# Second and third RMS norms: token-row scaling moved from GpSimd to VectorE, reading the row from PSUM, with the mixer's modulation pieces started later

A Trainium2 kernel in raw Bass, reviewed for correctness before it was run.

## The reference

~~~python
import math
import jax, jax.numpy as jnp
from jax import lax
import numpy as np
D_MODEL = 2048
BATCH = 1
SEQ = 256
DEPTH = 1
CHUNK = 64
EPS = 1e-6
N_MOD = 9
D_FF = 5632
SSD_D_INNER = 2048
SSD_HEAD_DIM = 64
SSD_HEADS = SSD_D_INNER // SSD_HEAD_DIM
SSD_GROUPS = 8
SSD_STATE = 128
SSD_CONV = 4
SSD_XBC = SSD_D_INNER + 2 * SSD_GROUPS * SSD_STATE
ATT_HEADS = 16
ATT_KV_HEADS = 4
ATT_HEAD_DIM = 128
ATT_WIDTH = ATT_HEADS * ATT_HEAD_DIM
ATT_KV_WIDTH = ATT_KV_HEADS * ATT_HEAD_DIM
IDX_HEADS = 16
IDX_HEAD_DIM = 64
TOPK_MAX = 256
Q_BLOCK = 128
ALIBI_MAX_BIAS = 8.0
N_BRANCH = 2
IN_SPLITS = (SSD_D_INNER, SSD_XBC, SSD_HEADS, ATT_WIDTH, ATT_KV_WIDTH, ATT_KV_WIDTH,
             IDX_HEADS * IDX_HEAD_DIM, IDX_HEAD_DIM, IDX_HEADS, N_BRANCH * D_MODEL)
D_IN_PROJ = sum(IN_SPLITS)
kernel_name = 'hybrid_ssd_dsa_macaron_block'
def _rms(x, w):
    xf = x.astype(jnp.float32)
    y = xf * lax.rsqrt(jnp.mean(xf * xf, axis=-1, keepdims=True) + EPS)
    return (y * w.astype(jnp.float32)).astype(x.dtype)
def _modulate(x, shift, scale):
    return x * (1 + scale[:, None, :]) + shift[:, None, :]
def _swiglu(x, w1, w3, w2):
    return (jax.nn.silu(x @ w1) * (x @ w3)) @ w2
def _split_cols(u):
    outs, off = [], 0
    for n in IN_SPLITS:
        outs.append(u[..., off:off + n])
        off += n
    return outs
def _causal_dwconv(x, w, b):
    k, ch = w.shape
    y = lax.conv_general_dilated(x, w[:, None, :].astype(x.dtype), window_strides=(1,),
                                 padding=[(k - 1, 0)], dimension_numbers=('NWC', 'WIO', 'NWC'),
                                 feature_group_count=ch)
    return y + b
def _ssd_scan(xdt, dta, bm, cm):
    b, L, G, R, P = xdt.shape
    N = bm.shape[-1]
    nc = L // CHUNK
    def to_chunks(a):
        return jnp.moveaxis(a.reshape(b, nc, CHUNK, *a.shape[2:]), 1, 0)
    causal = jnp.tril(jnp.ones((CHUNK, CHUNK), bool))[None, :, :, None, None]
    def step(state, inp):
        xc, ac, bc, cc = inp
        acum = jnp.cumsum(ac, axis=1)
        seg = acum[:, :, None] - acum[:, None, :]
        decay = jnp.exp(jnp.where(causal, seg, -jnp.inf))
        cb = jnp.einsum('btgn,bsgn->btsg', cc, bc)
        y_diag = jnp.einsum('btsg,btsgr,bsgrp->btgrp', cb, decay, xc)
        y_off = jnp.einsum('btgn,bgrpn,btgr->btgrp', cc, state, jnp.exp(acum))
        a_last = acum[:, -1]
        w_s = jnp.exp(a_last[:, None] - acum)
        new_state = state * jnp.exp(a_last)[..., None, None] + jnp.einsum(
            'bsgn,bsgr,bsgrp->bgrpn', bc, w_s, xc)
        return new_state.astype(jnp.float32), (y_diag + y_off).astype(jnp.float32)
    state0 = jnp.zeros((b, G, R, P, N), jnp.float32)
    xs = (to_chunks(xdt), to_chunks(dta), to_chunks(bm), to_chunks(cm))
    _, ys = lax.scan(step, state0, xs)
    return jnp.moveaxis(ys, 0, 1).reshape(b, L, G, R, P).astype(xdt.dtype)
def _ssd_branch(z, xbc, dt_raw, conv_w, conv_b, dt_bias, a_log, d_skip, norm_w):
    b, L, _ = z.shape
    R = SSD_HEADS // SSD_GROUPS
    xbc = jax.nn.silu(_causal_dwconv(xbc, conv_w, conv_b))
    xs = xbc[..., :SSD_D_INNER].reshape(b, L, SSD_GROUPS, R, SSD_HEAD_DIM)
    bm = xbc[..., SSD_D_INNER:SSD_D_INNER + SSD_GROUPS * SSD_STATE].reshape(b, L, SSD_GROUPS, SSD_STATE)
    cm = xbc[..., SSD_D_INNER + SSD_GROUPS * SSD_STATE:].reshape(b, L, SSD_GROUPS, SSD_STATE)
    dt = jax.nn.softplus((dt_raw + dt_bias).astype(jnp.float32)).reshape(b, L, SSD_GROUPS, R)
    a = -jnp.exp(a_log.astype(jnp.float32)).reshape(SSD_GROUPS, R)
    y = _ssd_scan(xs * dt[..., None].astype(xs.dtype), dt * a, bm, cm)
    y = y + d_skip.reshape(SSD_GROUPS, R)[:, :, None] * xs
    y = y.reshape(b, L, SSD_D_INNER) * jax.nn.silu(z)
    y = _rms(y.reshape(b, L, SSD_GROUPS, SSD_D_INNER // SSD_GROUPS),
             norm_w.reshape(SSD_GROUPS, SSD_D_INNER // SSD_GROUPS))
    return y.reshape(b, L, SSD_D_INNER)
def _alibi_slopes():
    h = jnp.arange(1, ATT_HEADS + 1, dtype=jnp.float32)
    return jnp.exp2(-ALIBI_MAX_BIAS * h / ATT_HEADS)
def _dsa_branch(q, k, v, q_idx, k_idx, w_idx, positions, q_norm_w, k_norm_w):
    b, L, _ = q.shape
    rq = ATT_HEADS // ATT_KV_HEADS
    top_k = min(TOPK_MAX, L // 4)
    q = _rms(q.reshape(b, L, ATT_HEADS, ATT_HEAD_DIM), q_norm_w).reshape(b, L, ATT_KV_HEADS, rq, ATT_HEAD_DIM)
    k = _rms(k.reshape(b, L, ATT_KV_HEADS, ATT_HEAD_DIM), k_norm_w)
    v = v.reshape(b, L, ATT_KV_HEADS, ATT_HEAD_DIM)
    q_idx = q_idx.reshape(b, L, IDX_HEADS, IDX_HEAD_DIM)
    key_chunk = positions // CHUNK
    slopes = _alibi_slopes().reshape(ATT_KV_HEADS, rq)
    idx_scale = (IDX_HEAD_DIM * IDX_HEADS) ** -0.5
    att_scale = ATT_HEAD_DIM ** -0.5
    nblk = L // Q_BLOCK
    gather = jax.vmap(lambda arr, ix: arr[ix])
    def blocks(a):
        return jnp.moveaxis(a.reshape(b, nblk, Q_BLOCK, *a.shape[2:]), 1, 0)
    def one_block(inp):
        qb, qib, wb, pb = inp
        qchunk = pb // CHUNK
        rel = jax.nn.relu(jnp.einsum('bthd,bsd->bths', qib, k_idx))
        score = jnp.einsum('bths,bth->bts', rel, wb).astype(jnp.float32) * idx_scale
        admissible = key_chunk[:, None, :] <= qchunk[:, :, None]
        score = jnp.where(admissible, score, -jnp.inf)
        _, sel = lax.top_k(score, top_k)
        k_sel = gather(k, sel)
        v_sel = gather(v, sel)
        p_sel = gather(positions, sel)
        valid = (p_sel // CHUNK) <= qchunk[..., None]
        dist = jnp.abs(pb[..., None] - p_sel).astype(jnp.float32)
        logits = jnp.einsum('btgrd,btkgd->btgrk', qb, k_sel).astype(jnp.float32) * att_scale
        logits = logits - slopes[None, None, :, :, None] * dist[:, :, None, None, :]
        logits = jnp.where(valid[:, :, None, None, :], logits, -jnp.inf)
        probs = jax.nn.softmax(logits, axis=-1).astype(v.dtype)
        return jnp.einsum('btgrk,btkgd->btgrd', probs, v_sel)
    out = lax.map(one_block, (blocks(q), blocks(q_idx), blocks(w_idx), blocks(positions)))
    return jnp.moveaxis(out, 0, 1).reshape(b, L, ATT_WIDTH)
def _mixer(hn, positions, w_in, conv_w, conv_b, dt_bias, a_log, d_skip, ssd_norm,
           q_norm_w, k_norm_w, w_br_ssd, w_br_att, w_out):
    b, L, _ = hn.shape
    u = hn @ w_in
    z, xbc, dt_raw, q, k, v, q_idx, k_idx, w_idx, gate_logits = _split_cols(u)
    y_ssd = _ssd_branch(z, xbc, dt_raw, conv_w, conv_b, dt_bias, a_log, d_skip, ssd_norm)
    y_att = _dsa_branch(q, k, v, q_idx, k_idx, w_idx, positions, q_norm_w, k_norm_w)
    g = jax.nn.sigmoid(gate_logits).reshape(b, L, N_BRANCH, D_MODEL)
    merged = g[:, :, 0] * (y_ssd @ w_br_ssd) + g[:, :, 1] * (y_att @ w_br_att)
    return merged @ w_out
def setup_inputs(seed: int = 0) -> dict:
    key = jax.random.key(seed)
    ks = jax.random.split(key, 32)
    f32 = jnp.float32
    def nrm(k, shape, fan_in, gain=1.0):
        return jax.random.normal(k, shape, f32) * (gain * fan_in ** -0.5)
    def gain(k, shape):
        return 1.0 + 0.02 * jax.random.normal(k, shape, f32)
    x = jax.random.normal(ks[0], (BATCH, SEQ, D_MODEL), f32)
    c = jax.random.normal(ks[1], (BATCH, D_MODEL), f32)
    start = jax.random.randint(ks[2], (BATCH, 1), 0, 8, jnp.int32) * CHUNK
    positions = (start + jnp.arange(SEQ, dtype=jnp.int32)[None, :]).astype(jnp.int32)
    dt0 = jnp.exp(jax.random.uniform(ks[3], (DEPTH, SSD_HEADS), f32, math.log(1e-3), math.log(1e-1)))
    return {
        'x': x,
        'c': c,
        'positions': positions,
        'w_ada': nrm(ks[4], (DEPTH, D_MODEL, N_MOD * D_MODEL), D_MODEL, 0.5),
        'b_ada': 0.01 * jax.random.normal(ks[5], (DEPTH, N_MOD * D_MODEL), f32),
        'norm_ffn1': gain(ks[6], (DEPTH, D_MODEL)),
        'ffn1_w1': nrm(ks[7], (DEPTH, D_MODEL, D_FF), D_MODEL),
        'ffn1_w3': nrm(ks[8], (DEPTH, D_MODEL, D_FF), D_MODEL),
        'ffn1_w2': nrm(ks[9], (DEPTH, D_FF, D_MODEL), D_FF),
        'norm_mix': gain(ks[10], (DEPTH, D_MODEL)),
        'w_in': nrm(ks[11], (DEPTH, D_MODEL, D_IN_PROJ), D_MODEL),
        'ssd_conv_w': nrm(ks[12], (DEPTH, SSD_CONV, SSD_XBC), SSD_CONV),
        'ssd_conv_b': 0.01 * jax.random.normal(ks[13], (DEPTH, SSD_XBC), f32),
        'ssd_dt_bias': dt0 + jnp.log(-jnp.expm1(-dt0)),
        'ssd_a_log': jnp.log(jax.random.uniform(ks[14], (DEPTH, SSD_HEADS), f32, 1.0, 16.0)),
        'ssd_d': gain(ks[15], (DEPTH, SSD_HEADS)),
        'ssd_norm': gain(ks[16], (DEPTH, SSD_D_INNER)),
        'q_norm': gain(ks[17], (DEPTH, ATT_HEAD_DIM)),
        'k_norm': gain(ks[18], (DEPTH, ATT_HEAD_DIM)),
        'w_br_ssd': nrm(ks[19], (DEPTH, SSD_D_INNER, D_MODEL), SSD_D_INNER),
        'w_br_att': nrm(ks[20], (DEPTH, ATT_WIDTH, D_MODEL), ATT_WIDTH),
        'w_out': nrm(ks[21], (DEPTH, D_MODEL, D_MODEL), D_MODEL),
        'norm_ffn2': gain(ks[22], (DEPTH, D_MODEL)),
        'ffn2_w1': nrm(ks[23], (DEPTH, D_MODEL, D_FF), D_MODEL),
        'ffn2_w3': nrm(ks[24], (DEPTH, D_MODEL, D_FF), D_MODEL),
        'ffn2_w2': nrm(ks[25], (DEPTH, D_FF, D_MODEL), D_FF),
    }
def reference(x, c, positions, w_ada, b_ada, norm_ffn1, ffn1_w1, ffn1_w3, ffn1_w2, norm_mix, w_in,
              ssd_conv_w, ssd_conv_b, ssd_dt_bias, ssd_a_log, ssd_d, ssd_norm, q_norm, k_norm,
              w_br_ssd, w_br_att, w_out, norm_ffn2, ffn2_w1, ffn2_w3, ffn2_w2):
    h = x
    c_act = jax.nn.silu(c)
    for l in range(DEPTH):
        mod = c_act @ w_ada[l] + b_ada[l]
        sh1, sc1, g1, sh2, sc2, g2, sh3, sc3, g3 = jnp.split(mod, N_MOD, axis=-1)
        hn = _modulate(_rms(h, norm_ffn1[l]), sh1, sc1)
        h = h + 0.5 * g1[:, None, :] * _swiglu(hn, ffn1_w1[l], ffn1_w3[l], ffn1_w2[l])
        hn = _modulate(_rms(h, norm_mix[l]), sh2, sc2)
        h = h + g2[:, None, :] * _mixer(hn, positions, w_in[l], ssd_conv_w[l], ssd_conv_b[l],
                                        ssd_dt_bias[l], ssd_a_log[l], ssd_d[l], ssd_norm[l],
                                        q_norm[l], k_norm[l], w_br_ssd[l], w_br_att[l], w_out[l])
        hn = _modulate(_rms(h, norm_ffn2[l]), sh3, sc3)
        h = h + 0.5 * g3[:, None, :] * _swiglu(hn, ffn2_w1[l], ffn2_w3[l], ffn2_w2[l])
    return h
_drawn_inputs = setup_inputs
def setup_inputs(seed=0):
    import zlib
    import numpy as np
    out = dict(_drawn_inputs(seed))
    spreads = {}
    factors = {'b_ada': 4.66,
     'norm_ffn1': 8.0,
     'norm_mix': 4.638,
     'ssd_conv_b': 64.0,
     'ssd_d': 64.0,
     'ssd_norm': 64.0,
     'q_norm': 23.807,
     'k_norm': 24.474,
     'norm_ffn2': 22.068}
    for name, (base, spread) in spreads.items():
        noise = np.random.default_rng([zlib.crc32(name.encode()), seed]).standard_normal(out[name].shape)
        drawn = base * np.exp(spread * noise) if base else spread * noise
        out[name] = __import__('jax').numpy.asarray(drawn.astype(out[name].dtype))
    for name, factor in factors.items():
        out[name] = (out[name] * factor).astype(out[name].dtype)
    return out
~~~

## The kernel before

This version passed the check below.

Parts that the change does not touch are left out, as marked.

~~~python
from contextlib import ExitStack
import numpy as np
import concourse.bass as bass
from concourse import mybir
F32 = mybir.dt.float32
F32R = mybir.dt.float32r
I32 = mybir.dt.int32
ALU = mybir.AluOpType
ACT = mybir.ActivationFunctionType
AX = mybir.AxisListType
P = 128
T = 256
HALF = T // P
D = 2048
KT = D // P
FF = 5632
NB = 512
FBLK = FF // NB
QB = D // NB
UNIT = 2 * NB
UPB = KT // 2
RAW = 4
SPLIT = 4
LAG = 3
EPS = 1e-6
CHUNK = 64
N_MOD = 9
ADA_COLS = 1024
ADA_RING = 4
ADA_DEEP = 8
N_ADA = N_MOD * D // ADA_COLS
ADA_FIRST = 4
ADA_SHARE = (1, 4, 7)
N_SHARE = len(ADA_SHARE)
ADA_PEELED = (0, 2)
ADA_TRIP = 2
FOLD = 32
FOLD_COLS = 256
LOOP_FROM = (4, 2)
TRIPS = tuple((FBLK - 1 - o) // 2 for o in LOOP_FROM)
ADA_MIX = ADA_FIRST + ADA_PEELED[0] + ADA_TRIP * TRIPS[0]
ADA_MIXED = 3
ADA_MERGE = ADA_MIX + ADA_MIXED
ADA_FFN2 = ADA_MERGE + QB - 1
SSD_H = 32
GROUPS = 8
# ... lines 47 to 58 left out
HEADS = 16
KVH = 4
HD = 128
IDX_H = 16
TOPK = min(256, T // 4)
NEG = -1.0e30
TAKEN = -3.0e38
MASKED = 1.0e30
# ... lines 67 to 80 left out
def build(nc, x, c, positions, w_ada, b_ada, norm_ffn1, ffn1_w1, ffn1_w3, ffn1_w2, norm_mix, w_in,
# ... lines 82 to 92 left out
    KB = 1024
# ... lines 94 to 173 left out
    PADW = T + 4
    padded = place("padded", at_y, [2, 4, PADW])
    conv = place("conv", at_y + 9 * KB, [4, T])
    decay = place("decay", at_y, [3, 4, P])
    cb = place("cb", at_y + 6 * KB, [3, P])
    xdt = place("xdt", at_y + 8 * KB, [HALF, 4, 64])
    yg = place("yg", at_y + 10 * KB, [HALF, T])
    yg2 = place("yg2", at_y + 12 * KB, [HALF, T])
    qT = place("qT", at_y, [4, T])
    probs = place("probs", at_y + 4 * KB, [2, HALF, T])
    pT = place("pT", at_y + 8 * KB, [2, 2, T])
    sg0 = place("sg0", at_h, [HALF, NB])
    sg1 = place("sg1", at_h + 4 * KB, [HALF, NB])
    kT = place("kT", at_h + 8 * KB, [KVH, T])
    vt = place("vt", at_h + 12 * KB, [HALF, NB])
    qn = place("qn", at_temp, [HALF, NB])
    sq = place("sq", at_temp + 4 * KB, [HALF, NB])
    dist = place("dist", at_temp + 8 * KB, [HALF, T])
    score = place("score", at_temp + 10 * KB, [HALF, T])
    banned = place("banned", at_temp + 12 * KB, [HALF, T])
    rel = place("rel", at_temp + 14 * KB, [2, HALF, T])
    mT_hi = place("mT_hi", at_temp, [4, T], F32R)
    mT_lo = place("mT_lo", at_temp + 4 * KB, [4, T], F32R)
    gate_ffn = place("gate_ffn", at_temp + 44 * KB, [QB, NB])
    rstd_row = place("rstd_row", at_temp + 52 * KB, [T])
    gate_rows = place("gate_rows", at_temp + 53 * KB, [P])
    gate_mix = place("gate_mix", at_temp + 8 * KB, [QB, NB])
    gates = (gate_ffn, gate_mix, gate_ffn)
    kept_far = place("kept_far", at_temp + 68 * KB, [4, HALF, NB])
    kept_near = place("kept_near", at_temp + 44 * KB, [2, HALF, NB])
    gate_dram = nc.dram_tensor("gate_rows", (3, KT, P), F32).ap()
    h_dram = nc.dram_tensor("h_spill", (P, HALF, D), F32).ap()
    psum = ctx.enter_context(nc.psum_tensor("psum", [P, 8, NB], F32))
    def sem(name):
        return ctx.enter_context(nc.semaphore(name))
    raw_in = [sem(f"raw_in{k}") for k in range(RAW)]
    hi_ready = sem("hi_ready")
    split_ready = sem("split_ready")
    unit_done = sem("unit_done")
    first_in = [sem(f"first_in{k}") for k in range(ADA_DEEP)]
    ada_in = [sem(f"ada_in{k}") for k in range(ADA_RING)]
    ada_used = sem("ada_used")
    ada_taken = sem("ada_taken")
    part_kept = sem("part_kept")
    part_added = sem("part_added")
    fold_w_ready = sem("fold_w_ready")
    fold_step = sem("fold_step")
    fold_summed = sem("fold_summed")
    ada_summed = sem("ada_summed")
    mod_ready = sem("mod_ready")
    rows_in = sem("rows_in")
    c_in = sem("c_in")
    c_turned = sem("c_turned")
    c_ready = sem("c_ready")
    x_in = sem("x_in")
    consts = sem("consts")
    rows_turned = sem("rows_turned")
    cols_ready = sem("cols_ready")
    cact_ready = sem("cact_ready")
    squares = sem("squares")
    sums_ready = sem("sums_ready")
    staged = sem("staged")
    row_copied = sem("row_copied")
    row_ready = sem("row_ready")
    mean_ready = sem("mean_ready")
    rstd_ready = sem("rstd_ready")
    xn_ready = sem("xn_ready")
    scale_ready = sem("scale_ready")
    xn_turned = sem("xn_turned")
    xm_ready = sem("xm_ready")
    xhi_ready = sem("xhi_ready")
    xlo_ready = sem("xlo_ready")
    silu_ready = sem("silu_ready")
    prod_ready = sem("prod_ready")
    act_turned = sem("act_turned")
    ahi_ready = sem("ahi_ready")
    alo_ready = sem("alo_ready")
    y_added = sem("y_added")
    y_zero = sem("y_zero")
    gate_turned = sem("gate_turned")
    gate_copied = sem("gate_copied")
    gate_out = sem("gate_out")
    gate_ready = sem("gate_ready")
    gated = sem("gated")
# ... lines 258 to 320 left out
    FFN_UNITS = FBLK * 3 * UPB
    WBLOCKS = ([("b", i, B0 + i * NB) for i in range(2)] + [("c", i, C0 + i * NB) for i in range(2)]
# ... lines 323 to 325 left out
    NW = len(WBLOCKS)
    MIX = FFN_UNITS
    FRONT = MIX + UPB
    FRONT_COLS = SSD_H + G0 - KI0
    FRONT_KT = KT // 2
    FRONT_UNITS = range(FRONT, FRONT + 2)
    FRONT_END = FRONT + 2
# ... lines 333 to 336 left out
    MBODY = 5 * UPB
    MEND = M1 + (QB - 1) * MBODY
# ... lines 339 to 345 left out
    Y_ADDS = [0, (FBLK + QB) * QB]
    Y_MIX = FBLK * QB
    ffn_w = [(ffn1_w1[0], ffn1_w3[0], ffn1_w2[0]), (ffn2_w1[0], ffn2_w3[0], ffn2_w2[0])]
    ffn_norm_col = [16, 48]
    FIRST = 3 * UPB
    FIRST_ORDER = [(w, j) for j in range(UPB) for w in range(3)]
    FIRST_BANK = (0, 2, 6)
    W1_DONE = FIRST - 2
    SET_TILES = ((0, 4), (4, 4), (8, 4), (12, 4))
    SET_START = (0, 16, 32, 48, 64)
    SETS = len(SET_TILES)
    PIECES = SET_START[-1]
    LATE = (43, 20)
    def some(w, block, units):
        return [(w, block, u) for u in units]
    EARLY = (some("w3", 1, (0, 1)) + some("w1", 0, (0,)) + some("w1", 2, (0, 1)) + some("w1", 0, (1,))
# ... lines 362 to 374 left out
    RESIDENT = {("w1", 0): 0, ("w3", 0): 2, ("w1", 1): 6}
    KEPT = [("w3", 1), ("w1", 2), ("w3", 2), ("w1", 3), ("w3", 3), ("w1", 4)]
    KEPT_TO = [at_unit["w3", 1, 1], at_unit["w1", 2, 1], at_unit["w3", 2, 1], at_unit["w1", 3, 1],
               at_unit["w3", 3, 3], at_unit["w1", 4, 3]]
    ADDED = [(0, at_unit["w3", 1, 5], 4), (1, at_unit["w1", 2, 5], 4), (0, at_unit["w3", 1, 7], 4),
             (1, at_unit["w1", 2, 7], 0), (2, at_unit["w3", 2, 7], 2), (3, at_unit["w1", 3, 7], 0),
             (4, at_unit["w3", 3, 7], 2), (5, at_unit["w1", 4, 7], 0)]
    SUM_AT = {at_unit["w1", 1, 0]: 1, at_unit["w1", 1, 2]: 2, at_unit["w1", 1, 4]: 3}
    SUM_LAST = at_unit["w1", 1, 4]
    TURN_AT = [at_unit["w3", 1, 6], at_unit["w1", 2, 6], at_unit["w1", 3, 5], at_unit["w1", 4, 6]]
    TURN_BANK = [0, 6, 4, 4]
    SPLIT_AFTER = (14, 16, 17, 18, 20, 21, 22, 23, 25, 26, 27, 28, 31, 32, 33, 34, 35, 36, 37, 38, 39, 41, 42, 43, 44,
                   46, 47, 48, 49, 50, 51, 52, 53, 54, 55, 57, 58, 59, 60, 62, 63)
    SCALE_AFTER = (15, 32, 48)
    ROWS_AFTER = (16, 17, 33, 34, 49, 50)
    FIRST_UNITS_AFTER = (10, 12, 14, 15)
    FOLD_AT = {20: (0, 0), 24: (0, 1), 28: (0, 2), 32: (0, 3), 39: (1, 0), 41: (1, 1), 43: (1, 2), 45: (1, 3)}
# ... lines 392 to 419 left out
    BLOCK = 3 * UPB
    SECOND = 2 * UPB
    PEELED = (len(EARLY), FIRST + SECOND + BLOCK)
    BODY = 2 * BLOCK
    mod_cols = lambda chunk: slice(chunk * KT, (chunk + 1) * KT)
    def rows_cols(w, row, cols):
        return w[row:row + 2 * P, cols].rearrange("(k p) n -> p k n", p=P)
    def span(start, size):
        return slice(start, start + size) if isinstance(start, int) else bass.ds(start, size)
    def ffn_sources(f, first, i):
        w1, w3, w2 = ffn_w[f]
        if first:
# ... lines 432 to 470 left out
        k = (m - SET_START[e]) * each
        rows = [w_ada[0][(k + r) * P:(k + r + 1) * P, 0:2 * D].rearrange("p (c n) -> p c n", c=2) for r in range(each)]
        return [row[:, :, tile * P:(tile + count) * P] for row in rows]
    def landed_first(m):
        return sum(4 // SET_TILES[set_of(i)][1] for i in range(m % ADA_DEEP, m + 1, ADA_DEEP))
    def ada_row(slot):
        return ada_raw[:, slot, :] if slot < ADA_RING else ada_more[:, slot - ADA_RING, :]
    def ada_shared(m):
        return sum(1 for i in ADA_SHARE if i < m)
    def ada_own(m):
        return m - ada_shared(m)
    def ada_at(f, i):
        return LATE[f] + i * 5 // 4
    def ada_unit_after(where, w):
        if where in (0, 1):
            at = [ada_at(where, i) for i in range(ADA_PEELED[where] * KT)]
        elif where == "trip":
            at = [i * 5 // 4 for i in range(ADA_TRIP * KT)]
        else:
            at = [1 + 2 * i for i in range(KT)]
        return at.index(w) if w in at else None
    def mixed_ada(n):
        if n in FRONT_UNITS:
            return None
        i, w = divmod(n - MIX if n < FRONT else n - FRONT_END + UPB, 4 * UPB)
        at = [1 + 27 * k // 16 for k in range(KT)]
        return (ADA_MIX + i, at.index(w)) if i < ADA_MIXED and w in at else None
    BATCHES = ((ADA_FIRST, ADA_MIX), (ADA_MIX, ADA_FFN2), (ADA_FFN2, N_ADA))
    def turn_bank(f, j):
        return (2 if f == 0 else 0) + j % 2
    SECOND_BANKS = (2, 0, 2, 4)
    as2 = lambda t: t.rearrange("p (k n) -> p k n", k=2)
    block = ctx.enter_context(nc.Block())
    @block.sync
    def _(sp):
        def load_unit(n, source):
            s = n.slot(RAW)
            if n.n0 >= RAW:
                sp.wait_ge(split_ready, n.count(plus=1 - RAW))
            sp.dma_start(as2(raw[:, s, :]), source).then_inc(raw_in[s], 16)
        def load_ada(m, source):
            slot, _, free = ada_slot(m)
            if free is not None:
                sp.wait_ge(ada_used, free)
            sp.dma_start(ada_row(slot), source).then_inc(ada_in[slot], 16)
        sp.dma_start(h[:], x[0].rearrange("(s p) d -> p s d", p=P)).then_inc(x_in, 16)
        for u in range(LATE[0]):
            if u < RAW:
                sp.wait_ge(ada_used, ada_own(FIRST_UNITS_AFTER[u]))
            load_unit(At(u), early_source(u))
        for f in range(2):
# ... lines 522 to 548 left out
            for n in range(MIX, M0):
                if n in FRONT_UNITS:
# ... lines 551 to 554 left out
                    sp.dma_start(dst[:, :, 0:SSD_H],
                                 w_in[0][rows, DT0:DT0 + SSD_H].rearrange("(k p) n -> p k n", p=P)).then_inc(front_in[n - FRONT], 16)
                    sp.dma_start(dst[:, :, SSD_H:],
                                 w_in[0][rows, KI0:G0].rearrange("(k p) n -> p k n", p=P)).then_inc(raw_in[s], 16)
                    continue
                load_unit(At(n), mix_source(n))
# ... lines 561 to 580 left out
    def _(pool):
        nc.gpsimd.memset(ident[:], 0.0).then_inc(consts, 1)
        nc.gpsimd.memset(upper[:], 1.0).then_inc(consts, 1)
        nc.gpsimd.memset(ones[:], 1.0).then_inc(consts, 1)
        nc.gpsimd.memset(mhalf[:], -0.5).then_inc(consts, 1)
        pool.wait_ge(consts, 4)
        nc.gpsimd.affine_select(out=ident[:], in_=ident[:], compare_op=ALU.not_equal, fill=1.0, base=0,
                                pattern=[[1, P]], channel_multiplier=-1).then_inc(consts, 1)
        nc.gpsimd.affine_select(out=upper[:], in_=upper[:], compare_op=ALU.is_ge, fill=0.0, base=0,
                                pattern=[[1, P]], channel_multiplier=-1).then_inc(consts, 1)
        nc.gpsimd.memset(fold_w[:], 0.0).then_inc(fold_w_ready, 1)
        for g in range(P // FOLD):
            pool.wait_ge(fold_w_ready, g + 1)
            nc.gpsimd.affine_select(out=fold_w[:, 3 * FOLD:4 * FOLD], in_=fold_w[:, 3 * FOLD:4 * FOLD],
                                    compare_op=ALU.not_equal, fill=1.0, base=FOLD * g,
                                    pattern=[[1, FOLD]], channel_multiplier=-1).then_inc(fold_w_ready, 1)
        means = [0]
        def inverse_root(dst, mid, src, size, signal):
            nc.gpsimd.tensor_scalar(mid, src, 1.0 / size, EPS, ALU.mult, ALU.add).then_inc(mean_ready, 1)
            means[0] += 1
            pool.wait_ge(mean_ready, means[0])
            nc.gpsimd.tensor_tensor(dst, mid, mhalf[:, 0:src.shape[-1]], ALU.pow).then_inc(signal, 1)
        def norm(f):
            pool.wait_ge(sums_ready, f + 1)
            inverse_root(rstd[:], rbase[:], row_sums[:], D, rstd_ready)
            if f == 0:
                return
            pool.wait_ge(row_copied, f)
            rows = rstd_row[:].rearrange("p (o t) -> p o t", o=1).broadcast_to((P, 2, T))
            for j in range(UPB):
                pool.wait_ge(staged, UPB * f + j + 1)
                if j >= 2:
                    pool.wait_ge(xlo_ready, UPB * f + j - 1)
                nc.gpsimd.tensor_tensor(norm_tmp[:, j % 2], xT_raw[:, 2 * j:2 * j + 2, :], rows, ALU.mult).then_inc(xm_ready, 1)
        def gate(k):
            pool.wait_ge(gate_copied, k + 1)
            pool.dma_start(gate_dram[k], gate_rows[0:KT, :]).then_inc(gate_out, 16)
            pool.wait_ge(gate_out, 16 * (k + 1))
            pool.dma_start(gates[k][:].rearrange("p q (r n) -> p (q r) n", n=P),
                           gate_dram[k:k + 1].broadcast_to((P, KT, P))).then_inc(gate_ready, 16)
        def load_first(m):
            slot = m % ADA_DEEP
            old = m - ADA_DEEP
            if old in ADA_SHARE:
                pool.wait_ge(ada_taken, ada_shared(old + 1))
            elif old >= 0:
                pool.wait_ge(ada_used, ada_own(old + 1))
            sources = first_sources_of(m)
            for r, source in enumerate(sources):
                size = ADA_COLS // len(sources)
                dst = ada_row(slot)[:, r * size:(r + 1) * size].rearrange("p (c n) -> p c n", c=2)
                pool.dma_start(dst, source).then_inc(first_in[slot], 16)
        for m in range(ADA_DEEP + 2):
            load_first(m)
        norm(0)
        for m in range(ADA_DEEP + 2, PIECES):
            load_first(m)
        pool.wait_ge(xn_turned, UPB)
        nc.gpsimd.memset(y[:], 0.0).then_inc(y_zero, 1)
        gate(0)
        norm(1)
        pool.wait_ge(squares, 2 * QB)
        nc.gpsimd.memset(padded[:, :, :, 0:3], 0.0).then_inc(pads, 1)
        for n in range(MIX, M1):
            for g in range(GROUPS):
                if n == ssd_start[g] + 9:
                    pool.wait_ge(y_squares, g + 1)
                    inverse_root(y_rstd[:], y_base[:], y_sum[:], T, y_rstd_ready)
            for i, b in enumerate([at_block["k"]] + [at_block["q"] + j for j in range(4)]):
                if n == end[b] + 3:
                    pool.wait_ge(head_sums, i + 1)
                    inverse_root(h_rstd[:], h_base[:], h_sum[:], HD, head_rstd)
        gate(1)
        norm(2)
        pool.wait_ge(squares, 3 * QB)
        nc.gpsimd.memset(y[:], 0.0).then_inc(y_zero, 1)
        gate(2)
    @block.scalar
    def _(act):
        done = [0]
        def rows(dst, src):
            act.dma_start(dst, src).then_inc(rows_in, 16)
        act.dma_start(c_row[0:KT, :], c[0].rearrange("(r n) -> r n", n=P)).then_inc(c_in, 16)
# ... lines 664 to 677 left out
        def cast(n):
# ... lines 679 to 682 left out
            if n.per == 0 and n.n0 in FRONT_UNITS:
                act.wait_ge(front_in[n.n0 - FRONT], 16)
                size = FRONT_KT * FRONT_COLS
            nc.scalar.activation(w_hi[:, n.slot(SPLIT), 0:size], raw[:, n.slot(RAW), 0:size], ACT.Copy).then_inc(hi_ready, 1)
        def small_loads():
            def spread(dst, src):
                act.dma_start(dst, src.rearrange("(o n) -> o n", o=1).broadcast_to((P, src.shape[0]))).then_inc(pos_in, 16)
            spread(dt_bias[:], ssd_dt_bias[0])
            spread(a_exp[:], ssd_a_log[0])
# ... lines 692 to 704 left out
        def stage(f, j):
# ... lines 706 to 709 left out
            else:
                for k in range(2):
                    ins = nc.scalar.activation(xT_raw[:, 2 * j + k, :], psum[:, bank, k * T:(k + 1) * T], ACT.Copy,
                                               scale=scale_col[:, 2 * j + k:2 * j + k + 1])
            ins.then_inc(staged, 1)
        def norm_first():
            act.wait_ge(x_in, 16)
            for q in range(QB):
                square(0, q)
            act.wait_ge(rstd_ready, 1)
            for half in range(HALF):
                nc.scalar.activation(y[:, half, :], h[:, half, :], ACT.Copy, scale=rstd[:, half:half + 1]).then_inc(xn_ready, 1)
            for j in range(UPB):
                stage(0, j)
            cast_units(2)
            rows_of_set(0)
            cast_units(SPLIT)
        def turn_tail(f, n):
            for q in range(QB):
                cast_units(n + 2 * q + 5)
                act.wait_ge(h_ready, (f - 1) * QB + q + 1)
                square(f, q)
                if f == 1 and q == QB - 1:
                    act.dma_start(h_dram, h[:]).then_inc(h_spilled, 16)
                if q == 0:
                    act.wait_ge(scale_ready, SETS + f)
                stage(f, 2 * q)
                cast_units(n + 2 * q + 6)
                stage(f, 2 * q + 1)
        def gate_copy(k):
            act.wait_ge(gate_turned, k + 1)
            nc.scalar.activation(gate_rows[0:KT, :], psum[0:KT, 0, 0:P], ACT.Copy).then_inc(gate_copied, 1)
        def norm(f):
            act.wait_ge(row_ready, f)
            nc.scalar.activation(rstd_row[:], psum[:, 4, 0:T], ACT.Copy).then_inc(row_copied, 1)
            for j in range(UPB):
                act.wait_ge(xm_ready, UPB * f + j + 1)
                for k in range(2):
                    col = mod_cols((0, 3, 6)[f]).start + 2 * j + k
                    ins = nc.scalar.activation(xT_hi[:, 2 * j + k, :], norm_tmp[:, j % 2, k, :], ACT.Identity,
                                               bias=modT[:, col:col + 1])
                ins.then_inc(xhi_ready, 1)
                cast_units((0, MIX, ffn_base[1])[f] + j + 2)
        def rows_of_set(e):
            act.wait_ge(scale_ready, e + 1)
            for j in (2 * e, 2 * e + 1):
                if j >= 2:
                    act.wait_ge(xlo_ready, j - 1)
                for k in range(2):
                    col = 2 * j + k
                    ins = nc.scalar.activation(norm_tmp[:, j % 2, k, :], xT_raw[:, col, :], ACT.Identity,
                                               scale=scale_col[:, col:col + 1], bias=modT[:, col:col + 1])
                ins.then_inc(xm_ready, 1)
                act.wait_ge(xm_ready, j + 1)
                nc.scalar.activation(xT_hi[:, 2 * j:2 * j + 2, :], norm_tmp[:, j % 2], ACT.Copy).then_inc(xhi_ready, 1)
        def keep(i):
            act.wait_ge(unit_done, KEPT_TO[i] + 1)
            nc.scalar.activation(kept(i), psum[:, 4:4 + HALF, :], ACT.Copy).then_inc(part_kept, 1)
        def silu_kept(o, i):
            act.wait_ge(part_added, [a[0] for a in ADDED[2:]].index(i) + 3)
            act.wait_ge(prod_ready, o)
            nc.scalar.activation(silu_a[:], kept(i), ACT.Silu).then_inc(silu_ready, 1)
        def silu(o, bank=0):
            act.wait_ge(prod_ready, o.count()) if o.n0 else None
            nc.scalar.activation(silu_a[:], psum[:, bank:bank + HALF, :], ACT.Silu).then_inc(silu_ready, 1)
        def act_hi(o, bank=4):
            act.wait_ge(act_turned, o.count(plus=1))
            nc.scalar.activation(aT_hi[:], psum[:, bank:bank + 2, :].rearrange("p b (k t) -> p (b k) t", k=2),
                                 ACT.Copy).then_inc(ahi_ready, 1)
        def early():
            for n in range(SPLIT, len(EARLY)):
# ... lines 781 to 862 left out
        def conv_silu(b):
# ... lines 864 to 866 left out
            first = 0 if kind[b] == "xs" else 4 * i
            nc.scalar.activation(dst[:, first:first + 4, :], conv[:], ACT.Silu).then_inc(conv_out, 1)
        def by_group(bank):
            return psum[:, bank, :].rearrange("p (g n) -> p g n", g=2)
# ... lines 871 to 882 left out
        def front_copy():
            act.wait_ge(unit_done, FRONT_END)
            nc.scalar.activation(front_fm[0:FRONT_COLS, :], psum[0:FRONT_COLS, 5, 0:T], ACT.Copy).then_inc(front_copied, 1)
        def front_out():
            act.wait_ge(front_turned, 1)
# ... lines 888 to 894 left out
        def kiT_out():
            act.wait_ge(ki_turned, 1)
            nc.scalar.activation(kiT[:], psum[:, 5, 0:T], ACT.Copy).then_inc(kiT_ready, 1)
        def qi_out(b):
            i = WBLOCKS[b][1]
# ... lines 900 to 924 left out
        def q_out(i, j):
            act.wait_ge(head_turned, 1 + 2 * i + j + 1)
            act.wait_ge(q_scale_ready, 1)
            nc.scalar.activation(qT[:, 2 * j:2 * j + 2, :], psum[:, 7, :].rearrange("p (k t) -> p k t", k=2),
                                 ACT.Copy, scale=q_scale[:, 0:1]).then_inc(head_ready, 1)
        def index_relu(j):
            act.wait_ge(index_done, j + 1)
# ... lines 932 to 957 left out
        def probs_out(a):
# ... lines 959 to 961 left out
            nc.scalar.activation(pT[:, a % 2], psum[:, 6, :].rearrange("p (k t) -> p k t", k=2),
                                 ACT.Copy).then_inc(pT_ready, 1)
        def o_hi_out(a):
            act.wait_ge(o_done, a + 1)
            nc.scalar.activation(oT_hi[:, a, :], psum[:, 4, 0:T], ACT.Copy).then_inc(o_hi, 1)
        def gate_out(n, b, which):
            act.wait_ge(unit_done, n.count())
# ... lines 969 to 1058 left out
    def _(dve):
        done = [0]
        def sub(n):
            dve.wait_ge(hi_ready, n.count(plus=1))
            size = FRONT_KT * FRONT_COLS if n.per == 0 and n.n0 in FRONT_UNITS else UNIT
            nc.vector.tensor_tensor(w_lo[:, n.slot(SPLIT), 0:size], raw[:, n.slot(RAW), 0:size],
                                    w_hi[:, n.slot(SPLIT), 0:size], ALU.subtract).then_inc(split_ready, 1)
        def sub_units(upto):
            while done[0] < upto:
                sub(At(done[0]))
                done[0] += 1
        def ada_add(m, k):
# ... lines 1071 to 1074 left out
            if k == 0:
                if m.n0 == ADA_FIRST * KT:
                    dve.wait_ge(ada_summed, ADA_FIRST)
                nc.vector.tensor_scalar(acc[:], src, cact[:, 0:1], None, ALU.mult).then_inc(ada_used, 1)
            else:
                dve.wait_ge(ada_used, m.count())
                nc.vector.scalar_tensor_tensor(out=acc[:], in0=src, scalar=cact[:, k:k + 1], in1=acc[:],
                                               op0=ALU.mult, op1=ALU.add).then_inc(ada_used, 1)
        def ada_acc_of(e):
            return ada_acc[e.n0 % 2 if e.per == ADA_TRIP else 0]
        def fold(e, which=range(ADA_COLS // FOLD_COLS)):
# ... lines 1086 to 1091 left out
            for c in which:
# ... lines 1093 to 1096 left out
                dst = where[:, c * blocks:(c + 1) * blocks] if e.per == 0 else where[:, 0, c * blocks:(c + 1) * blocks]
                nc.vector.tensor_reduce(dst, fold_tmp[:].rearrange("p (b r) -> p b r", r=FOLD), AX.X, ALU.add).then_inc(fold_step, 1)
        def mods_out(i, bank):
            e, last = BATCHES[i]
            cols = slice(8 * e, 8 * last)
            dve.wait_ge(fold_summed, i + 1)
            nc.vector.tensor_tensor(modT[:, cols], psum[:, bank, 0:8 * (last - e)], badaT[:, cols],
                                    ALU.add).then_inc(mod_ready, last - e)
        def mod_first(e):
            tile, count = SET_TILES[e]
# ... lines 1107 to 1109 left out
            nc.vector.tensor_tensor(both(modT), psum[:, 4 + e % 2, 0:2 * count].rearrange("p (c k) -> p c k", c=2),
                                    both(badaT), ALU.add).then_inc(mod_ready, 1)
            dve.wait_ge(mod_ready, e + 1)
            part = slice(tile, tile + count)
            nc.vector.scalar_tensor_tensor(out=scale_col[:, part], in0=modT[:, mod_cols(1)][:, part], scalar=1.0,
                                           in1=vecT[:, KT:2 * KT][:, part], op0=ALU.add, op1=ALU.mult).then_inc(scale_ready, 1)
        nc.vector.memset(fold_tmp[:], 0.0).then_inc(fold_step, 1)
        dve.wait_ge(c_turned, 1)
# ... lines 1118 to 1123 left out
        def position_rows():
            dve.wait_ge(pos_in, 16 * 5)
            dve.wait_ge(cols_ready, 1)
            nc.vector.tensor_scalar(q_scale[:], vecT[:, 112:113], float(HD ** -0.5), None, ALU.mult).then_inc(q_scale_ready, 1)
            nc.vector.tensor_copy(key_pos[:], pos_row[:])
            nc.vector.tensor_copy(query_pos[:], pos_col[:]).then_inc(pos_ready, 1)
            dve.wait_ge(pos_ready, 1)
            nc.vector.tensor_scalar(pos_row[:], pos_row[:], 6, None, ALU.arith_shift_right)
            nc.vector.tensor_scalar(pos_col[:], pos_col[:], 6, None, ALU.arith_shift_right).then_inc(pos_ready, 1)
            dve.wait_ge(pos_ready, 2)
            nc.vector.tensor_copy(key_chunk[:], pos_row[:])
            nc.vector.tensor_copy(query_chunk[:], pos_col[:]).then_inc(pos_ready, 1)
        def sum_squares(f):
            dve.wait_ge(squares, QB * (f + 1))
            nc.vector.tensor_reduce(row_sums[:], ssum[:], AX.X, ALU.add).then_inc(sums_ready, 1)
        dve.wait_ge(cact_ready, 1)
        def ada_first(m):
# ... lines 1141 to 1177 left out
        def scale_out(f, mods):
            dve.wait_ge(mod_ready, mods)
            nc.vector.scalar_tensor_tensor(out=scale_col[:], in0=modT[:, mod_cols((1, 4, 7)[f])], scalar=1.0,
                                           in1=vecT[:, 16 * (f + 1):16 * (f + 1) + KT], op0=ALU.add,
                                           op1=ALU.mult).then_inc(scale_ready, 1)
        def lo(f, j):
            shift = mod_cols((0, 3, 6)[f]).start
            dve.wait_ge(xhi_ready, UPB * f + j + 1)
# ... lines 1186 to 1188 left out
            else:
                for k in range(2):
                    col = 2 * j + k
                    ins = nc.vector.scalar_tensor_tensor(out=xT_lo[:, col, :], in0=norm_tmp[:, j % 2, k, :],
                                                         scalar=modT[:, shift + col:shift + col + 1], in1=xT_hi[:, col, :],
                                                         op0=ALU.add, op1=ALU.subtract)
            ins.then_inc(xlo_ready, 1)
        def norm_first():
            for m in range(PIECES):
                if m not in ADA_SHARE:
                    ada_first(m)
                if m == 2:
                    sum_squares(0)
                if m == 8:
                    columns()
                if m in SCALE_AFTER:
                    mod_first(SCALE_AFTER.index(m))
                if m in ROWS_AFTER:
                    lo(0, ROWS_AFTER.index(m))
                if m in SPLIT_AFTER:
                    early_step(SPLIT_AFTER.index(m))
            for n in range(done[0], SUM_LAST + 2):
                early_step(n)
            mod_first(SETS - 1)
            for j in (UPB - 2, UPB - 1):
                lo(0, j)
        def norm(f):
            first = (0, MIX, ffn_base[1])[f]
            sum_squares(f)
            sub_units(first + 2)
            for j in range(UPB):
                if j:
                    lo(f, j - 1)
                    sub_units(first + j + 2)
                    ada_mixed() if f == 1 else ada_peeled(1)
            lo(f, UPB - 1)
        def prod(o, n, bank=2):
            dve.wait_ge(unit_done, n.count())
            dve.wait_ge(silu_ready, o.count(plus=1))
            if o.n0:
                dve.wait_ge(act_turned, o.count())
            nc.vector.tensor_tensor(act_tok[:], silu_a[:], psum[:, bank:bank + HALF, :], ALU.mult).then_inc(prod_ready, 1)
        def act_lo(o, bank=4):
            dve.wait_ge(ahi_ready, o.count(plus=1))
            nc.vector.tensor_tensor(aT_lo[:], psum[:, bank:bank + 2, :].rearrange("p b (k t) -> p (b k) t", k=2),
                                    aT_hi[:], ALU.subtract).then_inc(alo_ready, 1)
        def y_add(o, q, n, banks=(6, 4, 6, 4)):
            bank = banks[q]
            dve.wait_ge(unit_done, n.count())
            if o.n0 in (0, Y_MIX, Y_ADDS[1]) or o.per:
                dve.wait_ge(y_zero, 1 if o.n0 < Y_MIX else 2 if o.n0 < Y_ADDS[1] else 3)
            if o.n0:
                dve.wait_ge(y_added, o.count())
            cols = slice(q * NB, (q + 1) * NB)
            nc.vector.tensor_tensor(y[:, :, cols], psum[:, bank:bank + HALF, :], y[:, :, cols], ALU.add).then_inc(y_added, 1)
        def add_kept(count):
            i, last, bank = ADDED[count]
            dve.wait_ge(unit_done, last + 1)
            dve.wait_ge(part_kept, i + 1)
            if count >= 2 and i < 2:
                dve.wait_ge(part_added, i + 1)
            nc.vector.tensor_tensor(kept(i), psum[:, bank:bank + HALF, :], kept(i), ALU.add).then_inc(part_added, 1)
            return i
        def prod_kept(o, i, count):
# ... lines 1253 to 1273 left out
        def ffn(f):
# ... lines 1275 to 1283 left out
            def second(n, o, adds):
                for u in range(SECOND):
# ... lines 1286 to 1293 left out
                    if u in (12, 14):
                        q = (u - 12) // 2
                        y_add(adds + q, q, n + (UPB + 2 * q + 2), SECOND_BANKS)
            def hidden(n, o, adds, w0=0, ada=None, after_second=False):
                for u in range(BLOCK):
                    if n.per:
# ... lines 1300 to 1336 left out
        def finish(n, adds, k, factor):
            for q in range(QB):
# ... lines 1339 to 1362 left out
                dve.wait_ge(y_added, adds + q + 1)
                nc.vector.tensor_tensor(h[:, :, cols], h[:, :, cols], y[:, :, cols], ALU.add).then_inc(h_ready, 1)
        def pair(b):
            return 2 * (b % 2)
        def conv_tap(b, j):
# ... lines 1368 to 1371 left out
            for k in range(4):
# ... lines 1373 to 1375 left out
                nc.vector.scalar_tensor_tensor(out=conv[:, k, :], in0=padded[:, b % 2, k, j:j + T],
                                               scalar=convT[:, col:col + 1], in1=conv[:, k, :],
                                               op0=ALU.mult, op1=ALU.add).then_inc(taps, 1)
        steps = [0]
        def dt_do(ins):
# ... lines 1381 to 1410 left out
        def cum_out():
            dve.wait_ge(cum_ready, 1)
            dt_do(nc.vector.tensor_scalar(acum[:, 0:2, :], psum[:, 4, 0:64].rearrange("p (s n) -> p s n", s=2),
                                          -1.0, None, ALU.mult))
            nc.vector.tensor_tensor(acum[:, 2, :], psum[:, 4, 64:96], acum[:, 0, :], ALU.add).then_inc(acum_ready, 1)
        def ssd_segments(g):
            dve.wait_ge(cb_ready, g + 1)
# ... lines 1418 to 1439 left out
        def ssd_gate(g):
# ... lines 1441 to 1448 left out
            dve.wait_ge(y_step, 2 * g + 1)
            nc.vector.tensor_tensor(yg2[:], psum[:, 7, :].rearrange("p (s n) -> p s n", s=2), yg[:], ALU.add).then_inc(y_step, 1)
            dve.wait_ge(y_step, 2 * g + 2)
            nc.vector.tensor_tensor(yg[:], yg2[:], zs[:, g], ALU.mult).then_inc(y_gated, 1)
# ... lines 1453 to 1464 left out
        def head_sum(i):
            dve.wait_ge(sq_ready, i + 1)
            nc.vector.tensor_reduce(h_sum[:], sq[:].rearrange("p s (k d) -> p (s k) d", d=HD), AX.X, ALU.add).then_inc(head_sums, 1)
        def head_norm(i, b):
            dve.wait_ge(head_rstd, i + 1)
# ... lines 1470 to 1517 left out
        def top_out():
# ... lines 1519 to 1521 left out
            top_wait()
            nc.vector.tensor_tensor(dist[:], dist[:], score[:], ALU.add).then_inc(dist_ready, 1)
        def logits_out(a):
            dve.wait_ge(logits_done, a + 1)
# ... lines 1526 to 1530 left out
            nc.vector.scalar_tensor_tensor(out=probs[:, a % 2], in0=dist[:], scalar=-slope,
                                           in1=psum[:, 5, :].rearrange("p (s t) -> p s t", s=2),
                                           op0=ALU.mult, op1=ALU.add).then_inc(logit_step, 1)
            dve.wait_ge(logit_step, a + 1)
            nc.vector.tensor_reduce(row_max[:, a % 2, :], probs[:, a % 2], AX.X, ALU.max, negate=True).then_inc(logits_ready, 1)
# ... lines 1536 to 1551 left out
        def merge_att(n, b):
# ... lines 1553 to 1558 left out
            dve.wait_ge(pair_read[0], At(NW // 2 + 2 + 2 * b.n0, 2 if b.per else 0, b.trip).count())
            nc.vector.tensor_tensor(sg0[:], sg0[:], sg1[:], ALU.add).then_inc(merged, 1)
        def merged_lo(b):
            dve.wait_ge(m_hi, b.count(plus=1))
# ... lines 1563 to 1650 left out
    def _(pe):
        def turn(dst, src, rows_=P):
            return nc.tensor.transpose(dst, src, ident[0:rows_, 0:rows_])
        def unit(n, hi, lo, kt, bank, first, last):
            pe.wait_ge(split_ready, n.count(plus=1))
            s = n.slot(SPLIT)
# ... lines 1657 to 2152 left out
_INS = ['x', 'c', 'positions', 'w_ada', 'b_ada', 'norm_ffn1', 'ffn1_w1', 'ffn1_w3', 'ffn1_w2', 'norm_mix', 'w_in',
        'ssd_conv_w', 'ssd_conv_b', 'ssd_dt_bias', 'ssd_a_log', 'ssd_d', 'ssd_norm', 'q_norm', 'k_norm',
        'w_br_ssd', 'w_br_att', 'w_out', 'norm_ffn2', 'ffn2_w1', 'ffn2_w3', 'ffn2_w2']
def kernel(**inputs):
# ... lines 2157 to 2160 left out
    for name in _INS:
        a = np.ascontiguousarray(inputs[name])
        arrays[f"in_{name}"] = a
        args.append(nc.dram_tensor(f"in_{name}", a.shape, mybir.dt.from_np(a.dtype), kind="ExternalInput").ap())
    out = nc.dram_tensor("out", (1, T, D), F32, kind="ExternalOutput").ap()
# ... lines 2166 to 2169 left out
~~~

## The change

For the norms before the mixer and before the second FFN, the product of the transposed activations with the 1/rms row moves from GpSimd to VectorE. VectorE reads the row straight from PSUM bank 4, so ScalarE's copy into `rstd_row` and its semaphore go away. VectorE also computes mean plus epsilon, and GpSimd keeps only the power. The products run two tiles ahead of the low-part subtraction, and the mixer's modulation accumulation starts ten unit positions later so that VectorE is free during the norm.

~~~diff
--- before.py
+++ after.py
@@ -194,9 +194,8 @@
     rel = place("rel", at_temp + 14 * KB, [2, HALF, T])
     mT_hi = place("mT_hi", at_temp, [4, T], F32R)
     mT_lo = place("mT_lo", at_temp + 4 * KB, [4, T], F32R)
     gate_ffn = place("gate_ffn", at_temp + 44 * KB, [QB, NB])
-    rstd_row = place("rstd_row", at_temp + 52 * KB, [T])
     gate_rows = place("gate_rows", at_temp + 53 * KB, [P])
     gate_mix = place("gate_mix", at_temp + 8 * KB, [QB, NB])
     gates = (gate_ffn, gate_mix, gate_ffn)
     kept_far = place("kept_far", at_temp + 68 * KB, [4, HALF, NB])
@@ -232,9 +231,9 @@
     cact_ready = sem("cact_ready")
     squares = sem("squares")
     sums_ready = sem("sums_ready")
     staged = sem("staged")
-    row_copied = sem("row_copied")
+    row_mean = sem("row_mean")
     row_ready = sem("row_ready")
     mean_ready = sem("mean_ready")
     rstd_ready = sem("rstd_ready")
     xn_ready = sem("xn_ready")
@@ -488,14 +487,15 @@
             at = [i * 5 // 4 for i in range(ADA_TRIP * KT)]
         else:
             at = [1 + 2 * i for i in range(KT)]
         return at.index(w) if w in at else None
+    MIXED_FROM = UPB + 2
     def mixed_ada(n):
         if n in FRONT_UNITS:
             return None
-        i, w = divmod(n - MIX if n < FRONT else n - FRONT_END + UPB, 4 * UPB)
+        i, w = divmod((n - MIX if n < FRONT else n - FRONT_END + UPB) - MIXED_FROM, 4 * UPB)
         at = [1 + 27 * k // 16 for k in range(KT)]
-        return (ADA_MIX + i, at.index(w)) if i < ADA_MIXED and w in at else None
+        return (ADA_MIX + i, at.index(w)) if 0 <= i < ADA_MIXED and w in at else None
     BATCHES = ((ADA_FIRST, ADA_MIX), (ADA_MIX, ADA_FFN2), (ADA_FFN2, N_ADA))
     def turn_bank(f, j):
         return (2 if f == 0 else 0) + j % 2
     SECOND_BANKS = (2, 0, 2, 4)
@@ -600,19 +600,10 @@
             means[0] += 1
             pool.wait_ge(mean_ready, means[0])
             nc.gpsimd.tensor_tensor(dst, mid, mhalf[:, 0:src.shape[-1]], ALU.pow).then_inc(signal, 1)
         def norm(f):
-            pool.wait_ge(sums_ready, f + 1)
-            inverse_root(rstd[:], rbase[:], row_sums[:], D, rstd_ready)
-            if f == 0:
-                return
-            pool.wait_ge(row_copied, f)
-            rows = rstd_row[:].rearrange("p (o t) -> p o t", o=1).broadcast_to((P, 2, T))
-            for j in range(UPB):
-                pool.wait_ge(staged, UPB * f + j + 1)
-                if j >= 2:
-                    pool.wait_ge(xlo_ready, UPB * f + j - 1)
-                nc.gpsimd.tensor_tensor(norm_tmp[:, j % 2], xT_raw[:, 2 * j:2 * j + 2, :], rows, ALU.mult).then_inc(xm_ready, 1)
+            pool.wait_ge(row_mean, f)
+            nc.gpsimd.tensor_tensor(rstd[:], rbase[:], mhalf[:, 0:HALF], ALU.pow).then_inc(rstd_ready, 1)
         def gate(k):
             pool.wait_ge(gate_copied, k + 1)
             pool.dma_start(gate_dram[k], gate_rows[0:KT, :]).then_inc(gate_out, 16)
             pool.wait_ge(gate_out, 16 * (k + 1))
@@ -631,9 +622,10 @@
                 dst = ada_row(slot)[:, r * size:(r + 1) * size].rearrange("p (c n) -> p c n", c=2)
                 pool.dma_start(dst, source).then_inc(first_in[slot], 16)
         for m in range(ADA_DEEP + 2):
             load_first(m)
-        norm(0)
+        pool.wait_ge(sums_ready, 1)
+        inverse_root(rstd[:], rbase[:], row_sums[:], D, rstd_ready)
         for m in range(ADA_DEEP + 2, PIECES):
             load_first(m)
         pool.wait_ge(xn_turned, UPB)
         nc.gpsimd.memset(y[:], 0.0).then_inc(y_zero, 1)
@@ -739,10 +731,8 @@
         def gate_copy(k):
             act.wait_ge(gate_turned, k + 1)
             nc.scalar.activation(gate_rows[0:KT, :], psum[0:KT, 0, 0:P], ACT.Copy).then_inc(gate_copied, 1)
         def norm(f):
-            act.wait_ge(row_ready, f)
-            nc.scalar.activation(rstd_row[:], psum[:, 4, 0:T], ACT.Copy).then_inc(row_copied, 1)
             for j in range(UPB):
                 act.wait_ge(xm_ready, UPB * f + j + 1)
                 for k in range(2):
                     col = mod_cols((0, 3, 6)[f]).start + 2 * j + k
@@ -1211,18 +1201,30 @@
                 early_step(n)
             mod_first(SETS - 1)
             for j in (UPB - 2, UPB - 1):
                 lo(0, j)
+        def row_scale(f, j):
+            if j == 0:
+                dve.wait_ge(row_ready, f)
+            dve.wait_ge(staged, UPB * f + j + 1)
+            row = psum[:, 4, 0:T].rearrange("p (o t) -> p o t", o=1).broadcast_to((P, 2, T))
+            nc.vector.tensor_tensor(norm_tmp[:, j % 2], xT_raw[:, 2 * j:2 * j + 2, :], row, ALU.mult).then_inc(xm_ready, 1)
         def norm(f):
             first = (0, MIX, ffn_base[1])[f]
+            sub_units(first + 1)
             sum_squares(f)
+            dve.wait_ge(sums_ready, f + 1)
+            nc.vector.tensor_scalar(rbase[:], row_sums[:], 1.0 / D, EPS, ALU.mult, ALU.add).then_inc(row_mean, 1)
+            row_scale(f, 0)
+            row_scale(f, 1)
             sub_units(first + 2)
             for j in range(UPB):
-                if j:
-                    lo(f, j - 1)
-                    sub_units(first + j + 2)
+                lo(f, j)
+                if j + 2 < UPB:
+                    row_scale(f, j + 2)
+                if j + 1 < UPB:
+                    sub_units(first + j + 3)
                     ada_mixed() if f == 1 else ada_peeled(1)
-            lo(f, UPB - 1)
         def prod(o, n, bank=2):
             dve.wait_ge(unit_done, n.count())
             dve.wait_ge(silu_ready, o.count(plus=1))
             if o.n0:
~~~

## The check

The check is the build for the chip, then a run in the instruction-level simulator with its race detector on. The run must end, and the outputs must be finite and agree with the reference within bounds. The ways it can end:

A. it passes
B. a data race: two accesses to the same memory (SBUF, PSUM or DRAM) that nothing orders, a PSUM bank conflict among them
C. a semaphore race: a wait that different increments can meet, or an increment or clear that is not ordered with a wait and can change what the wait sees
D. deadlock or hang: instructions wait on each other for ever, whether the build finds the cycle, the simulator stops, or the run times out
E. NaN or inf turns up in an output or on the way
F. wrong values: finite, but they differ from the reference by more than the check allows
G. a read of memory that was never written or still holds another tile's data, or an access out of bounds
H. the build refuses the kernel: no space, an operand or instruction that the hardware rules do not allow, or a check of the builder such as low-precision accumulation
I. the chip stops the program with an error

## The review, before the run

**Row in PSUM bank 4.** PE writes it, and DVE now reads it eight times, from `row_scale(f, 0)` to `row_scale(f, 7)`. The first read follows `dve.wait_ge(row_ready, f)`. PE must not reuse bank 4 before the eighth read. That read is issued at j = 5, before `lo(f, 6)` and `lo(f, 7)`. A matmul on tile 7 needs `xT_lo`, hence `xlo_ready` at 8f+8. `lo(f, 7)` waits on `xhi_ready`, which follows `xm_ready` 8f+8, the eighth product itself.

Before that point PE's visible targets are other banks. Staging uses `turn_bank`, banks 0 and 1 for f ≥ 1. The first mixer block appears to use pair 0, and FFN2 starts with banks 0, 2 and 6. `front_copy` reads bank 5, and `cum_out` uses bank 4 only after the front units. The PE body is not shown, so this rests on those consumers.

**norm_tmp.** Two slots.
- `row_scale(f, j+2)` overwrites the slot that `lo(f, j)` and ScalarE read.
- ScalarE's read is closed by the `xhi_ready` wait inside `lo(f, j)`.
- DVE's own read is closed only by program order. The old Pool wait on `xlo_ready` is gone, and nothing between the two DVE instructions waits for it.
- This is write-after-read on one in-order engine. The Trainium skill's VectorE page reports stale results for same-engine read-after-write, which is a different case.
- The read-after-write from product to `lo` goes through `xm_ready`, ScalarE and `xhi_ready`.
- This unsynchronised pair deserves the least trust. `position_rows` does wait in a similar place, so the detector's rule cannot be read off the code.

**rbase, rstd, row_sums.** DVE waits for `sums_ready` f+1 before reading `row_sums`. Pool waits for `row_mean` 1 and 2, one increment per norm. Pool's first use of `rbase` precedes ScalarE's `rstd_ready` wait, and through `squares` it precedes DVE's write. PE's read of `rstd` for f = 1 reaches Pool's next write through `row_ready`, DVE and `row_mean`. `means[0]` is a Python counter, so fewer `mean_ready` increments stay consistent.

**xm_ready.** ScalarE gives eight for f = 0, then DVE gives eight per norm. The waits at 8f+j+1 match.

**Deadlock, norm entry.** `sub_units(first + 1)` now precedes `sum_squares`. ScalarE casts unit `first` inside `turn_tail`, up to n+12. With n the start of the last eight w2 units, that is `first`+4. No cast there needs the new row products.

**Deadlock, inner loop.** At j = 2 DVE subtracts unit `first`+4. ScalarE casts it after `xhi` 3, which needs product 3, issued at j = 1. At j = 6 unit `first`+8 needs ScalarE's j = 7, and product 7 was issued at j = 5. The cast of `first`+4 needs PE to finish unit `first`, which needs only `lo(f, 0)`. The loop closes.

**Pool runs ahead.** It leaves `norm` much earlier. The memsets of `padded` and `y` still follow `pool.wait_ge(squares, 2 * QB)` and `3 * QB`. The squares follow `h_ready`, which follows the last read of `y`.

**mixed_ada.** Positions shift by 10, and negative quotients are rejected by `0 <= i`. The last addition moves from position 64+26 = 90 to 100. The column split gives twenty blocks, about 160 positions, so it ends before the merge. Loads and additions presumably share this function and move together. The fold of pieces 10 to 12 is in unshown code.

**Sub and ada sequence.** The old j = 1..7 and the new j = 0..6 give the same bounds, `first`+3 to `first`+9, so `ada_peeled(1)` sees the same progress.

**Operands.** One SBUF and one PSUM input, fp32, SBUF output, all starting at partition 0. The PSUM page of the Trainium skill allows one PSUM tensor input per VectorE instruction. The broadcast is a zero step in a free dimension.

**Numerics.** The arithmetic and the row values are the same as before.

**Removed names.** No visible use of `row_copied` or `rstd_row` remains.

A 0.74, B 0.11, C 0.02, D 0.05, E 0.01, F 0.03, G 0.01, H 0.02, I 0.01

Forecast: A

## The result

The version failed with a data race.

~~~text
RaceCondition: Single-core race (core 0)
WRITE(norm_tmp_109) without proper synchronization with prior op READ(norm_tmp_109) which is DVE instruction #590, but this WRITE is only synchronized with DVE instructions through #587.
Prior Instruction I-6704 : DVE TensorScalarPtr wait:S[xhi_ready]>=9 out=[dt.float32r@xT_lo_53_set:[[4096, 128], [1, 256]]] in=[dt.float32@norm_tmp_109_set:[[1024, 128], [1, 256]], dt.float32@modT_60_set+48:[[144, 128], [1, 1]], dt.float32r@xT_hi_52_set:[[4096, 128], [1, 256]]] op0=AluOpType.add reverse0=False op1=AluOpType.subtract reverse1=False apply_transpose=False is_tensor_scalar_addr=False is_scalar_tensor_tensor=True is_tensor_tensor_scan=False negate_second_output=False 
Current Instruction I-6707 : DVE TensorTensor wait:S[staged]>=11 out=[dt.float32@norm_tmp_109_set:[[1024, 128], [1, 512]]] in=[dt.float32@xT_raw_54_set+1024:[[4096, 128], [1, 512]], dt.float32@psum_set+2048:[[4096, 128], [0, 2], [1, 256]]] op=AluOpType.mult  update:S[xm_ready]++1
~~~

## The repair

A later version passed the same check. Against the failing version:

~~~diff
--- before.py
+++ after.py
@@ -1200,35 +1200,38 @@
             for n in range(done[0], SUM_LAST + 2):
                 early_step(n)
             mod_first(SETS - 1)
             for j in (UPB - 2, UPB - 1):
                 lo(0, j)
         def row_scale(f, j):
             if j == 0:
                 dve.wait_ge(row_ready, f)
             dve.wait_ge(staged, UPB * f + j + 1)
+            if j >= 2:
+                dve.wait_ge(xlo_ready, UPB * f + j - 1)
             row = psum[:, 4, 0:T].rearrange("p (o t) -> p o t", o=1).broadcast_to((P, 2, T))
             nc.vector.tensor_tensor(norm_tmp[:, j % 2], xT_raw[:, 2 * j:2 * j + 2, :], row, ALU.mult).then_inc(xm_ready, 1)
         def norm(f):
             first = (0, MIX, ffn_base[1])[f]
             sub_units(first + 1)
             sum_squares(f)
             dve.wait_ge(sums_ready, f + 1)
             nc.vector.tensor_scalar(rbase[:], row_sums[:], 1.0 / D, EPS, ALU.mult, ALU.add).then_inc(row_mean, 1)
             row_scale(f, 0)
             row_scale(f, 1)
             sub_units(first + 2)
             for j in range(UPB):
                 lo(f, j)
+                if j + 1 < UPB:
+                    sub_units(first + j + 3)
                 if j + 2 < UPB:
                     row_scale(f, j + 2)
                 if j + 1 < UPB:
-                    sub_units(first + j + 3)
                     ada_mixed() if f == 1 else ada_peeled(1)
         def prod(o, n, bank=2):
             dve.wait_ge(unit_done, n.count())
             dve.wait_ge(silu_ready, o.count(plus=1))
             if o.n0:
                 dve.wait_ge(act_turned, o.count())
             nc.vector.tensor_tensor(act_tok[:], silu_a[:], psum[:, bank:bank + HALF, :], ALU.mult).then_inc(prod_ready, 1)
         def act_lo(o, bank=4):
             dve.wait_ge(ahi_ready, o.count(plus=1))
~~~

## Which parts matter

Each of these was run through the same check:

- only the part of the repair at lines 1209 to 1209 (from `row = psum[:, 4, 0:T].rearrange("p (o t) -> p o t", o=1).broadcast_to(`) of the failing version: passed the check
- only the part of the repair at lines 1222 to 1222 (from `if j + 2 < UPB:`) of the failing version: failed with a data race, as before
- only the part of the repair at lines 1225 to 1225 (from `sub_units(first + j + 3)`) of the failing version: failed with a data race, as before

## Why

**The fault.** `norm_tmp` has two slots, chosen by `j % 2`, and on DVE nothing but program order places the refill of a slot after DVE's own last read of it. In the new `norm`, `lo(f, j)` is followed directly by `row_scale(f, j + 2)`. `lo(f, j)` reads `norm_tmp[:, j % 2, k, :]`. `row_scale(f, j + 2)` writes `norm_tmp[:, j % 2]`, the same slot. Its only waits are on `staged` and, at j = 0, on `row_ready`.

Before the change GpSimd made this write, and from j = 2 on it first executed `pool.wait_ge(xlo_ready, UPB * f + j - 1)`. `xlo_ready` is the semaphore that the last instruction of `lo` increments. The product moved to DVE and this wait was dropped.

**The message, counted out.** UPB is 8.
- The prior read waits for `xhi_ready>=9`, which is 8·1 + 0 + 1, so it comes from `lo(1, 0)`. It reads `modT` at +48, which is `mod_cols(3).start`, and writes `xT_lo` column 0. It is therefore the k = 0 instruction.
- The write waits for `staged>=11`, which is 8·1 + 2 + 1, so it is `row_scale(1, 2)`. `xT_raw+1024` is tile 4 of 256 columns, and `psum+2048` is bank 4.
- Both touch `norm_tmp` from offset 0. The first reads 256 elements there and the second writes 512.

The write is called synchronized with DVE only through #587, while the read is #590. The visible code order fits these numbers if `sub_units(first + 2)` subtracts one unit: #587 is `row_scale(1, 0)`, #588 is `row_scale(1, 1)`, #589 is that subtraction and #590 is the read. DVE's wait on `xhi_ready` 9 reaches ScalarE, which waited for `xm_ready` 9. That increment belongs to `row_scale(1, 0)`. So the newest DVE instruction whose completion is proven by a semaphore is #587. The exact numbering is an inference from this order.

Program order on one engine does not count for the checker here. ScalarE's read of the slot was never the problem, because it is closed by the `xhi_ready` wait inside `lo`.

**The repair.** The lines that matter are `if j >= 2:` and `dve.wait_ge(xlo_ready, UPB * f + j - 1)` in `row_scale`. For `row_scale(1, 2)` the wait is for 9. `norm_first` gives eight increments: six through `ROWS_AFTER` and two at the end. The ninth comes from the second instruction of `lo(1, 0)`. The wait is therefore for exactly the missing completion, and it cannot block for ever, because `lo(f, j)` stands ahead of `row_scale(f, j + 2)` in DVE's own order. The run with only this part passed.

The wait states a real ordering of read before overwrite, so for the checker's model it is a cure. Whether the chip needed it is a separate question.

**What has nothing to do with it.** The repair also moves `sub_units(first + j + 3)` ahead of `row_scale(f, j + 2)`. Only the insertion, and only the removal of the old call, each failed with a data race, as before. An extra DVE instruction between the read and the write does not prove that the read has completed. `sub` waits for `hi_ready`, which does not depend on the `lo(f, j)` just issued.

**Not settled.** The run stopped at the first report. Later tiles and the norm before the second FFN have the same missing order by the code, but no message shows them. What the moved `sub_units` gains is not shown either; it puts work between `lo` and the new wait.

## On a chip

Probably only the checker objects: the code issues the read before the overwrite on one engine, and the Trainium skill's page on DVE scalar operands and state calls the DVE's queue a single in-order queue. The skill's VectorE page measures stale data for a same-engine read after a write with no semaphore, but nothing shown measures a write after a read, so harmlessness on silicon is not established.

## The review in hindsight

The review found the exact pair and named it the place that "deserves the least trust", then forecast A with B at 0.11. Its statements "This is write-after-read on one in-order engine" and that the measured read-after-write is "a different case" are right as far as the skill's pages go. The step that went wrong is letting them carry the forecast: they concern what the silicon would do, while the check includes a race detector.

It also concluded that "the detector's rule cannot be read off the code", though the place it cited says a good deal. In `position_rows`, DVE reads `pos_row` with `nc.vector.tensor_copy(key_pos[:], pos_row[:])`, executes `dve.wait_ge(pos_ready, 1)`, and only then overwrites `pos_row`. That is a same-engine write after a read, and the passing kernel pays a wait for it.

The review's own finding that the wait on `xlo_ready` is gone and "nothing between the two DVE instructions waits for it" then pointed to B. Its remaining counts agree with the later pass: `xm_ready`, bank 4, and the order of `sub_units` against the casts.

## What to carry to other kernels

When an operation moves from one engine to another, list every wait the old issuer executed and find what replaces each; when the new engine is VectorE, as here, a wait on its own semaphore is not made redundant by program order under this race detector. For a slot that is refilled, check every reader separately, including the engine that now does the writing. Another instruction placed between the read and the overwrite did not satisfy the check; of the variants run, only those with a wait on the reader's completion did.
